# A change to a kernel

A Trainium2 kernel in raw Bass. Each change is traced through the code before it is run; then its result is given, and at the end why.

## The inputs

From the reference program:

~~~python
D_MODEL = 1024
BATCH = 1
SEQ = 256
DEPTH = 2
MEM_LEN = 256
HEAD_DIM = 64
ROPE_THETA = 10000.0
NORM_EPS = 1e-6
BLOCK = 128
SWA_HEADS = 8
SWA_KV_HEADS = 2
SWA_WINDOW = 128
MLA_HEADS = 8
MLA_Q_RANK = 384
MLA_KV_RANK = 256
MLA_NOPE_DIM = 64
MLA_ROPE_DIM = 32
MLA_V_DIM = 64
A_Q = SWA_HEADS * HEAD_DIM
A_KV = SWA_KV_HEADS * HEAD_DIM
EVEN_IN = A_Q + 2 * A_KV + MLA_Q_RANK + MLA_KV_RANK + MLA_ROPE_DIM
EVEN_SPLITS = [A_Q, A_Q + A_KV, A_Q + 2 * A_KV, A_Q + 2 * A_KV + MLA_Q_RANK,
               A_Q + 2 * A_KV + MLA_Q_RANK + MLA_KV_RANK]
EVEN_OUT = SWA_HEADS * HEAD_DIM + MLA_HEADS * MLA_V_DIM
DIL_HEADS = D_MODEL // HEAD_DIM
DIL_PATTERNS = ((128, 1), (512, 4), (2048, 16))
X_HEADS = 4
X_HEAD_DIM = 128
FFN_HIDDEN = -(-8 * D_MODEL // (3 * 256)) * 256
GRID_W = 64
CTX_LEN = 256
EPS = 1e-6
POOL_WINDOWS = (2, 4, 8, 16)
POOL_GROUPS = 4
POOL_GROUP_DIM = D_MODEL // 16
POOL_WIDTH = POOL_GROUPS * POOL_GROUP_DIM
SGU_CHUNK = 128
SGU_HEADS = 4
NA_KH = 8
def setup_inputs(seed=0):
    out = dict(first_inputs(seed))
    for name, value in second_inputs(seed + 1).items():
        if name != "x":
            out[name + "_2"] = value
    return out
def setup_inputs(seed=0):
    import zlib
    import numpy as np
    out = dict(_drawn_inputs(seed))
    spreads = {}
    factors = {'l0_mix_norm': 8.0,
     'l0_sinks': 7.463,
     'l0_q_norm': 8.0,
     'l0_kv_norm': 8.0,
     'l0_x_norm': 8.0,
     'l0_mem_norm': 8.0,
     'l0_ffn_norm': 6.231,
     'l1_mix_norm': 8.0,
     'l1_x_norm': 8.0,
     'l1_mem_norm': 8.0,
     'l1_ffn_norm': 6.571,
     'ctx_2': 21.48,
     'pool_scale_2': 2.708,
     'na_rpb_2': 7.528,
     'c_ctx_2': 8.0}
    for name, (base, spread) in spreads.items():
        noise = np.random.default_rng([zlib.crc32(name.encode()), seed]).standard_normal(out[name].shape)
        drawn = base * np.exp(spread * noise) if base else spread * noise
        out[name] = jnp.asarray(drawn.astype(out[name].dtype))
    for name, factor in factors.items():
        out[name] = (out[name] * factor).astype(out[name].dtype)
    return out
~~~

## The kernel

This version passes the check below. Parts that the changes do not touch are left out, as marked.

~~~python
from contextlib import ExitStack
import numpy as np
import concourse.bass as bass
from concourse import mybir
F32 = mybir.dt.float32
F32R = mybir.dt.float32r
I32 = mybir.dt.int32
ACT = mybir.ActivationFunctionType
ALU = mybir.AluOpType
AX = mybir.AxisListType
P = 128
D = 1024
KD = D // P
S = 256
# ... lines 15 to 17 left out
SWA_H, MLA_H, DIL_H, X_H, NA_H = 8, 8, 16, 4, 8
FFN1 = 2816
FFN2 = 4096
BANK = 512
# ... lines 22 to 24 left out
CONST_COLS = {}
# ... lines 26 to 33 left out
VEC_A = [("l0_mix_norm", 8), ("l0_x_norm", 8), ("l0_mem_norm", 8), ("l0_ffn_norm", 8),
# ... lines 35 to 41 left out
        at = base
# ... lines 43 to 47 left out
def constants():
    c = np.zeros((P, NCONST), np.float32)
    def put(name, a):
        lo, hi = CONST_COLS[name]
# ... lines 52 to 88 left out
    spread = np.zeros((P, 4, P))
# ... lines 90 to 93 left out
def masks():
# ... lines 95 to 103 left out
    return np.ascontiguousarray(m.reshape(P, 3 * BANK)).astype(np.float32)
def pool_matrices():
    t = np.arange(S)
    a = np.zeros((4, S, S))
    for g, w in enumerate((2, 4, 8, 16)):
        lo, hi = np.clip(t - w // 2, 0, S), np.clip(t + w - w // 2, 0, S)
        inside = (t[:, None] >= lo[None, :]) & (t[:, None] < hi[None, :])
        a[g] = inside / (hi - lo)[None, :] - np.eye(S)
    a = a.reshape(4, NB, P, S).transpose(2, 1, 0, 3)
    return np.ascontiguousarray(a.reshape(P, NB * 4 * S)).astype(np.float32)
def build(nc, A, out):
    vcol = vec_columns()
    ctx = ExitStack()
    with ctx:
        def sb(name, shape, dt=F32):
            return ctx.enter_context(nc.sbuf_tensor(name, shape, dt))
        def sem(name):
            return ctx.enter_context(nc.semaphore(name))
        XC = sb("resid", [P, KD, 2 * S])
# ... lines 123 to 128 left out
        BIAS = sb("bias", [P, NB, NA_H, S])
        MASK = sb("mask", [P, 3 * BANK])
        CST = sb("cst", [P, NCONST])
        ROPE = sb("rope", [P, 4, S])
        SM = sb("scores", [P, 4, BANK])
        RSTD = sb("rstd", [P, 2 * S])
        PT = sb("probs_t", [P, 2, 2, BANK])
        VEC = sb("vec", [P, 256])
        MODC = sb("mod", [P, 96, 2])
        MGAIN = sb("mgain", [P, 2, KD, 2])
        SILC = sb("silc", [P, KD, 32])
        SINK = sb("sink", [P, 2, SWA_H])
        STAT = sb("stat", [P, 6, 8])
# ... lines 142 to 150 stand in the diff
        RROW2 = bass.AP(tensor=RROW.tensor, offset=RROW.offset, ap=[list(RROW.ap[0]), [0, 2], [1, S]])
        SKEW = nc.dram_tensor("skew", [2, 120, 64, 127], F32, kind="Internal").ap()
        def const(name, rows=P):
            lo, hi = CONST_COLS[name]
            return CST[0:rows, lo:hi]
        ident, ones = const("ident"), const("ones")
        row_of_two = [bass.AP(tensor=ident.tensor, offset=ident.offset + e, ap=[[ident.ap[0][0], 2], [0, 64]])
                      for e in range(2)]
        def view(t, base, shape, p0=0, p1=P):
# ... lines 160 to 167 left out
            return bass.AP(tensor=t[:].tensor, offset=p0 * n + base, ap=[[n, p1 - p0]] + dims)
        TMP = view(PT, 2 * BANK, (2, BANK))
        def wk(base, *shape, **kw):
            return view(WK, base, shape, **kw)
        class Pair:
            def __init__(self, high, low):
                self.high, self.low = high, low
            def tokens(self, lo, hi):
                return Pair(self.high[:, :, lo:hi], self.low[:, :, lo:hi])
            def tiles(self, lo, hi):
                return Pair(self.high[:, lo:hi, :], self.low[:, lo:hi, :])
# ... lines 179 to 244 left out
        def part(src, base, n, at=0):
# ... lines 246 to 361 left out
        pieces, raw_at, landed, after, arrivals = {}, {}, {}, {}, []
# ... lines 363 to 383 left out
        def two_blocks(q, k, mask, v, dst, dv, h, sink=None, past=False):
            lo = 64 * (h % 2) if dv == 64 else 0
# ... lines 386 to 453 left out
        root_done = sem("root_done")
        gain_done = sem("gain_done")
        spread_done = sem("spread_done")
        val_done = sem("val_done")
# ... lines 458 to 536 left out
        def _(pe):
            st = {"phase": 0, "acc": 0, "unit": 0, "split": 0, "task": 0, "sq": 0, "freed": 0, "store": 0,
                  "pair": 0, "rope": 0, "spread": 0, "steps": 0}
            mm = nc.tensor.matmul
# ... lines 541 to 619 left out
            def turned(w, cols, src, kt, T, M=P, ready=None):
# ... lines 621 to 669 left out
            def columns():
# ... lines 671 to 675 left out
                for c in range(4):
                    ins = nc.tensor.transpose(cols_bank[p][:, P * c:P * c + P], RSTD[:, P * c:P * c + P], ident)
                ins.then_inc(cols_full, 1)
            def late_rows(q):
# ... lines 680 to 682 left out
                for s in range(vectors(q)):
                    for j in range(4):
                        ins = mm(PSO[32 * j:32 * j + 32, S * s:S * s + S], ones[:, 0:32],
                                 mod_sum(q, s)[:, S * j:S * j + S], start=True, stop=True)
                ins.then_inc(mod_summed, 1)
            def late_columns(q):
# ... lines 689 to 691 left out
                for c in range(2 * vectors(q)):
                    ins = nc.tensor.transpose(PSS[1][:, P * c:P * c + P], RSTD[:, P * c:P * c + P], ident)
# ... lines 694 to 702 left out
            def mean_square(sq, nt, T, busy=0):
                b, w = bank(), T // 4
                for k in range(nt):
                    if k == nt - 2:
                        keep_busy(busy, PSO)
                    st["sq"] += 1
                    pe.wait_ge(sq_done, st["sq"])
                    for j in range(4):
# ... lines 711 to 716 stand in the diff
                st["spread"] += 1
                pe.wait_ge(root_done, st["spread"])
                for j in range(4):
                    ins = mm(dst[:, to + w * j:to + w * j + w], sel[:, P * j:P * j + P], RSTD[:, at:at + w],
                             start=True, stop=True)
                if column:
                    for j in range(4):
                        lo = w * (j % 2)
                        ins = mm(dst[lo:lo + w, T + j // 2:T + j // 2 + 1], RSTD[:, at:at + w], sel[:, P * j:P * j + 1],
                                 start=True, stop=True)
                ins.then_inc(spread_done, 1)
            def keep_busy(n, spare):
                for _ in range(n):
                    nc.tensor.transpose(spare[:, 0:P], ident, ident)
            def copied(g):
                pe.wait_ge(acc_free[g % 4], g // 4 + 1)
            def rotate(raw, rot, name, g):
                copied(g)
                for r in raw:
# ... lines 736 to 739 left out
                    for j in range(r.shape[1]):
                        ins = mm(b[p0:p0 + n, S * j:S * j + S], rot[p0:p0 + n, p0:p0 + n], r[:, j, :],
                                 start=True, stop=True)
                    ins.then_inc(acc_full, 1)
            def attention(tasks, mods=0, lead=None, tail=None, keys=None, ropes=None, late=None, busy={}):
# ... lines 745 to 748 left out
                def scores(j):
# ... lines 750 to 752 left out
                    for n in range(2):
                        for e in range(2):
                            q, k, at = tasks[2 * j + e]["scores"][n]
                            ins = mm(PSS[e][:, at:at + k.shape[1]], q, k, start=True, stop=True)
# ... lines 757 to 768 left out
                def output(j):
# ... lines 770 to 774 left out
                    for n in range(kb):
                        for e in range(2):
                            t = tasks[2 * j + e]
                            lo, dv, c = t["at"]
                            v, at, w, to = t["sums"][n]
# ... lines 780 to 785 left out
                pe.wait_ge(rope_done, turned_by if ropes is None else ropes)
# ... lines 787 to 848 left out
            def turn_out(u, g):
# ... lines 850 to 854 left out
                for k in (2 * u, 2 * u + 1):
                    if u == 3:
                        copied(g + k - (KD - 1))
                    for t in range(NB):
                        ins = nc.tensor.transpose(OUT_T[t][k // 4][:, P * (k % 4):P * (k % 4) + P],
                                                  XC[:, k, P * t:P * t + P], ident)
                ins.then_inc(turned_out, 1)
            def last_product(src, step):
                x, far = src.tokens(0, S), src.tokens(S, 2 * S)
                four = [P * j for j in range(4)]
                wa, a = grid(take(4, 512), 4, 512), st["split"] - 1
                turned(wa, four, x, 4, S)
                step()
                wb, b = grid(take(4, 512), 4, 512), st["split"] - 1
                turned(wb, four, x, 4, S)
                step()
                turned(wa, four[0:2], far, 4, S)
                mean_square(sq_half[0], KD, S)
                acc = bank()
                for j in range(2):
                    c = slice(P * (2 + j), P * (3 + j))
# ... lines 876 to 878 left out
                    if j == 0:
                        spread(S)
                ins.then_inc(acc_full, 1)
                split_free[a] = (acc_full, st["acc"])
                turned(wb, four[0:2], far, 4, S)
                late_rows(5)
                turned(wb, four[2:4], far, 4, S)
# ... lines 886 to 897 left out
                    ins.then_inc(acc_full, 1)
            def by_head_tile(n):
# ... lines 900 to 906 stand in the diff
            b = bank()
# ... lines 908 to 916 stand in the diff
                if l == 0:
                    project(1, at_pair, ready=ready)
                    pe.wait_ge(mem_in, 16)
                    turn_in(nat[1])
# ... lines 921 to 927 stand in the diff
                    b = bank()
                    for t in range(NB):
                        c = slice(P * t, P * t + P)
# ... lines 931 to 940 left out
                    for m in range(2):
                        c = slice(P * m, P * m + P)
# ... lines 943 to 945 left out
                        if m == 0:
                            spread(S)
# ... lines 948 to 950 left out
                    rotate(swa_raw, const("rot64"), "swa", st["acc"] - 3)
# ... lines 952 to 954 left out
                    turned(w, [96 * h for h in range(4)], cqn, 3, S, M=96)
                    mean_square(sq_ckv, 2, S)
                    turned(w, [96 * h for h in range(4, 6)], cqn, 3, S, M=96)
                    used()
                    spread(S, at=S)
                    turned(grid(take(3, 192), 3, 192), [0, 96], cqn, 3, S, M=96)
                    used()
                    heads = lambda x, k: x[:, k, :].rearrange("p (h d) -> p h d", h=8)[:, :, 64:128]
                    def mla_lead():
                        wh, wl = w = grid(take(2, 1024), 2, 1024)
                        need(st["store"])
                        turned(w, [P * h for h in range(8)], ckvn, 2, S)
                        rotate(mla_raw, const("rot_mla"), "mla", st["acc"] - 5)
                        for t in range(NB):
                            c = slice(P * t, P * t + P)
# ... lines 970 to 977 left out
                else:
                    out = []
                    for i in range(10):
# ... lines 981 to 983 left out
                        else:
                            values(1)
# ... lines 986 to 992 stand in the diff
                    attention(dil_tasks, MODS, lead=lambda: values(1), tail=heads_product, busy={(1, "scores"): 5, (1, "second"): 6})
                pe.wait_ge(cols_free, st["pair"])
                side_by_side(3, ot)
# ... lines 996 to 1002 stand in the diff
                project(2, ot, m=4, kt=4, ready=by_head_tile(4))
                ready = one_by_one()
# ... lines 1005 to 1009 left out
                for kind, c in ffn_turns:
                    tiles = FFN_CHUNKS[c][1]
                    if kind == "in" and c == 0:
# ... lines 1013 to 1019 stand in the diff
                    if kind == "in":
                        st["store"] += tiles // 2
                        done[c] = st["store"]
                    else:
                        need(done[c])
# ... lines 1025 to 1031 stand in the diff
                            side_by_side(4, hidden(c, S), kt=tiles)
            for l in range(2):
                T = 2 * S if l == 0 else S
                blocks = list(range(T // P))
                if l == 0:
# ... lines 1037 to 1041 left out
                    b = bank()
                    for j, t in enumerate((2, 3)):
                        ins = product(b[:, 256 * j:256 * j + 256],
# ... lines 1045 to 1051 stand in the diff
                    straight(wb, 256, at_pair, KD, [0, 1])
                    split_free[bb] = (acc_full, st["acc"])
                    mean_square(sq_last, KD, S)
# ... lines 1055 to 1064 left out
                if l == 0:
                    spread(S, at=P, dst=PSO, to=0)
# ... lines 1067 to 1071 left out
                for s in range(T // S):
                    b = bank()
                    for i in range(2):
                        for t in range(NB):
                            for e in range(2):
                                g = 2 * i + e
                                ins = mm(b[64 * e:64 * e + 64, S * i:S * i + S], pn[:, NB * s + t, 64 * g:64 * g + 64],
                                         pool_a[:, t, g, :], start=t == 0, stop=t == 1)
                    ins.then_inc(acc_full, 1)
                if l:
                    spread(S, at=S)
                for s in range(T // S):
# ... lines 1084 to 1086 left out
                    for i in range(2):
                        ins = mm(b[:, S * i:S * i + S], wpool[:, i, :], po[:, i, S * s:S * s + S], start=True, stop=True)
                    ins.then_inc(acc_full, 1)
                pe.wait_ge(ln_done, 4 if l == 0 else 6)
                for s in range(T // S):
# ... lines 1092 to 1094 left out
                    for i in range(2):
                        for c in range(NB):
                            for e in range(2):
                                h, at = 2 * i + e, S * i + P * c
                                ins = mm(b[64 * e:64 * e + 64, at:at + P], vs[:, NB * s + c, 64 * h:64 * h + 64],
# ... lines 1100 to 1102 left out
                for i in range(5):
# ... lines 1104 to 1109 left out
                    if i:
                        rotate(na_raw(T)[i - 1:i], const("rot_axial"), f"na{l}",
                               st["acc"] - 1 - (len(banks(2, T)) if i < 2 else 2))
                gates = []
                def gate_tail(stores):
                    gates.append(take(8, P))
                    turned(grid(gates[0], 8, P), [0], at_pair, KD, T)
# ... lines 1117 to 1122 left out
                for src, kt in ((pot(T), 2), (sot(T), 2), (ot_na(T), 4)):
                    for m in range(KD):
# ... lines 1125 to 1129 left out
                        else:
                            w = take(8, P)
                            turned(grid(w, 8, P), [0], at_pair, KD, T)
                        turned(grid(w, kt, P, base=8 * P), [0], src, kt, T)
# ... lines 1134 to 1136 left out
                if l:
                    side_by_side(4, merged(T), ready=lambda k: base + k + 1)
# ... lines 1139 to 1147 stand in the diff
                if l == 0:
                    tables_free.append(st["split"] + 8)
# ... lines 1150 to 1156 left out
                for kind, c in ffn2_turns(T):
                    if kind == "in":
# ... lines 1159 to 1165 left out
                        st["store"] += tiles * T // BANK
# ... lines 1167 to 1186 left out
        def _(pool):
# ... lines 1188 to 1204 left out
            def rope(raw, cosv, name):
                for g, r in zip(rotated[name], raw):
                    pool.wait_ge(acc_full, g + 1)
                    nc.gpsimd.tensor_tensor(r, r, cosv(r), ALU.mult).then_inc(rot_done, 1)
                    st["rot"] += 1
                    pool.wait_ge(rot_done, st["rot"])
            def attention(tasks, lead=None):
                slots, first = prob_slots(tasks), st["task"]
                for n, t in enumerate(tasks):
# ... lines 1214 to 1217 left out
                    nc.gpsimd.tensor_scalar(p, p, STAT[:, n % len(slots), 6:7], None, ALU.mult).then_inc(p_done, 1)
                st["task"] += len(tasks)
            def bias(l):
# ... lines 1221 to 1230 left out
                for i in range(NB * NA_H):
                    pool.wait_ge(w_low, split_pieces[bias_split[l] + i])
                    row = BIAS[:, i // NA_H, i % NA_H, :]
                    nc.gpsimd.tensor_tensor(row, row, win, ALU.add).then_inc(bias_done, 1)
# ... lines 1235 to 1251 left out
        def _(act):
# ... lines 1253 to 1303 left out
            def residual_squares(units, sq, T, gain=None):
# ... lines 1305 to 1307 left out
                for u in range(units):
                    if u < units - 1:
                        split()
                    for i in range(n * u // units, n * (u + 1) // units):
                        g = st["acc"] + i
                        act.wait_ge(acc_free[g % 4], g // 4 + 1)
                        for k in range(KD * i // n, KD * (i + 1) // n):
                            nc.scalar.activation(sq[:, k, 0:T], XC[:, k, 0:T], ACT.Square,
                                                 scale=1.0 if gain is None else gain[:, k:k + 1]).then_inc(sq_done, 1)
                st["acc"] += n
            def half_squares(s, g, k0):
                act.wait_ge(acc_free[g % 4], g // 4 + 1)
                for k in (k0, k0 + 1):
                    nc.scalar.activation(sq_half[s][:, k, :], XC[:, k, S * s:S * s + S], ACT.Square).then_inc(sq_done, 1)
            def gained_highs(units, gain, n=4):
                nc.scalar.activation(SCRATCH[:, st["roots"] % 11:st["roots"] % 11 + 1], EPSC[:], ACT.Sqrt)
                st["roots"] += 1
                for u in range(units):
                    if u < units - 1:
                        split()
                    for i in range(n * u // units, n * (u + 1) // units):
# ... lines 1329 to 1331 left out
                        for k in tiles:
                            st["store"] += 1
                            nc.scalar.activation(at_pair.high[:, k, 0:S], XC[:, k, 0:S], ACT.Copy,
                                                 scale=VEC[:, gain + k:gain + k + 1]).then_inc(high_done, 1)
                        for k in tiles:
                            nc.scalar.activation(sq1[:, k, :], XC[:, k, 0:S], ACT.Square).then_inc(sq_done, 1)
# ... lines 1338 to 1423 left out
            def late_copy(q):
# ... lines 1425 to 1428 left out
                nc.scalar.activation(RSTD[:, 0:n], PSO[:, 0:n], ACT.Copy).then_inc(late_copied, 1)
# ... lines 1430 to 1433 left out
            def modulation_rows(upto):
                while st["pair"] < upto:
# ... lines 1436 to 1438 left out
                    nc.scalar.activation(RSTD[:], pair_bank[p][:], ACT.Copy).then_inc(rows_copied, 1)
# ... lines 1440 to 1448 left out
            nc.scalar.activation(VEC[:, 128:244], b[:, 128:244], ACT.Copy).then_inc(free, 1)
# ... lines 1450 to 1455 left out
            for l in range(2):
                if l == 0:
# ... lines 1458 to 1465 left out
                    nc.scalar.activation(ROOTED, VEC[:, f:f + KD], ACT.Square).then_inc(gain_done, 1)
# ... lines 1467 to 1560 left out
                for kind, c in ffn_turns:
# ... lines 1562 to 1594 left out
                    elif l and (kind, c) == ffn_turns[2]:
                        st["acc"] += 8
                        split(2)
                        for k in range(KD):
                            nc.scalar.activation(sq_ctx[:, k, :], XC[:, k, S:2 * S], ACT.Square).then_inc(sq_done, 1)
# ... lines 1600 to 1604 left out
            for l in range(2):
                T = 2 * S if l == 0 else S
                if l == 0:
# ... lines 1608 to 1611 left out
                    for k in range(KD):
                        nc.scalar.activation(sq_last[:, k, :], XC[:, k, 0:S], ACT.Square).then_inc(sq_done, 1)
# ... lines 1614 to 1678 left out
                for kind, c in ffn2_turns(T):
# ... lines 1680 to 1697 left out
                    else:
                        if l and (kind, c) == ffn2_turns(T)[-1]:
# ... lines 1700 to 1712 left out
                            for j in range(2):
                                y = out_nat[:, 1, BANK * j:BANK * j + BANK]
                                nc.scalar.activation(y, y, ACT.Copy, scale=RCOL[:, 1:2]).then_inc(fin_out, 1)
                                act.wait_ge(fin_out, j + 1)
                                act.dma_start(out[0, P:2 * P, BANK * j:BANK * j + BANK], y).then_inc(out_sem, 16)
# ... lines 1718 to 1746 left out
            act.wait_ge(out_sem, 32)
            assert st["split"] == len(split_ids)
# ... lines 1749 to 1755 stand in the diff
            BIG = 3.0e38
            def link(ins):
                st["chain"] += 1
                ins.then_inc(chain["dve"], 1)
                dve.wait_ge(chain["dve"], st["chain"])
            def bank():
# ... lines 1762 to 1764 left out
                return PSACC[g % 4], acc_free[g % 4]
            def own(free):
                dve.wait_ge(free, (st["acc"] - 1) // 4 + 1)
            def split_piece(s, n):
# ... lines 1769 to 1772 left out
                r, c = raw_at[u, n], slice(w0, w0 + nw)
# ... lines 1774 to 1784 left out
            def tmp_like(i, d):
                return view(PT, BANK * (2 + i % 2), tuple(d.shape[1:]))
            def low():
# ... lines 1788 to 1790 left out
                if shifts is None:
# ... lines 1792 to 1808 left out
            def inverted(T, at=0):
                g = st["acc"]
                st["acc"] += 1
# ... lines 1812 to 1825 stand in the diff
                for n, d in enumerate(dsts):
                    if lead is not None and n == 2:
                        lead()
                    if halfway is not None and 2 * n == len(dsts) + 1:
                        flush()
                        halfway()
# ... lines 1832 to 1839 stand in the diff
                flush()
            def gain_tiles(src, dsts, T, gain, at=0):
                k = 0
                for d in dsts:
# ... lines 1844 to 1862 stand in the diff
                m = 48 * l + 24 * which + 8
                for s in range(1 if l and which else 2):
                    link(V.scalar_tensor_tensor(MGAIN[:, which, :, s], MODC[:, m:m + 8, s], 1.0,
                                                VEC[:, gcol:gcol + 8], ALU.add, ALU.mult))
            def mod_tiles(l, which, dsts, T, s0=0, k=0, hold=False):
                for d in dsts:
                    i = room()
                    t = tmp_like(i, d.high)
# ... lines 1871 to 1878 stand in the diff
                    k += d.high.shape[1]
# ... lines 1880 to 1886 stand in the diff
                    st["store"] += 1
                    dve.wait_ge(high_done, st["store"])
                    V.scalar_tensor_tensor(at_pair.low[:, k, 0:S], XC[:, k, 0:S], VEC[:, gain + k:gain + k + 1],
# ... lines 1890 to 1899 stand in the diff
                                       ALU.mult).then_inc(acc_free[g % 4], 1)
            def memory(l, lo=0, hi=4):
                gain = vcol[f"l{l}_mem_norm"]
                for n, d in list(enumerate(mem_chunks()))[lo:hi]:
                    i = room()
                    t = tmp_like(i, d.high)
                    for j in range(2):
                        k = 2 * n + j
                        ins = V.tensor_scalar(t[:, j, :], memn[:, k, :], VEC[:, gain + k:gain + k + 1], None, ALU.mult)
# ... lines 1909 to 1917 left out
            def modulation(upto):
                while st["mod"] < upto:
# ... lines 1920 to 1923 left out
                    bias = VEC[:, bm:bm + 4]
# ... lines 1925 to 1928 left out
                    V.tensor_tensor(new, new, bass.AP(tensor=bias.tensor, offset=bias.offset,
                                                      ap=[list(bias.ap[0]), list(bias.ap[1]), [0, 2]]), ALU.add)
            late_ops = [(n, i, s) for n, (q, j, kt) in enumerate(late_mods) for i in range(kt) for s in range(vectors(q))]
            def late_op():
                n, i, s = late_ops[st["added"]]
# ... lines 1934 to 1941 left out
                else:
                    dve.wait_ge(mod_added, st["added"] - vectors(q) + 1)
# ... lines 1944 to 1959 left out
            def turned(ins):
                st["turned"] += 1
                ins.then_inc(rope_done, 1)
                dve.wait_ge(rope_done, st["turned"])
            def key_turned():
                b, free = bank()
                V.tensor_tensor(kr_turned[:, 0, :], b[64:96, 0:S], sin_mla(kr)[:, 0, :], ALU.mult).then_inc(free, 1)
# ... lines 1967 to 1972 left out
            def rope(raw, sinv):
                dve.wait_ge(stored, st["store"])
                for i, r in enumerate(raw):
# ... lines 1976 to 1980 left out
                    V.tensor_tensor(tmp, rot, sinv(r), ALU.mult).then_inc(free, 1)
# ... lines 1982 to 1985 left out
            def final_tiles(u):
# ... lines 1987 to 1989 left out
                for t in (1, 0):
# ... lines 1991 to 1993 left out
                    V.tensor_tensor(out_nat[:, t, c], OUT_T[t][u // 2][:, S * (u % 2):S * (u % 2) + S], out_gain[:, c],
                                    ALU.mult).then_inc(fin_y, 1)
            def first_halves(dst):
                for j in range(2):
                    b, free = bank()
                    st["relu"] += 1
                    dve.wait_ge(relu_done, st["relu"])
# ... lines 2001 to 2039 left out
            def attention(tasks, mods=0, lead=None, both=False, between=()):
# ... lines 2041 to 2066 left out
                def inverse(n):
# ... lines 2068 to 2075 left out
                    if both:
                        p = slots[n % len(slots)][:, 0:S]
                        V.tensor_scalar(p, p, stat[:, 6:7], None, ALU.mult).then_inc(p_done, 1)
                    p, c = slots[n % len(slots)][:, S:2 * S], 5 + t["nq"]
                    V.tensor_scalar(p, p, stat[:, c:c + 1], None, ALU.mult).then_inc(p_done_dve, 1)
# ... lines 2081 to 2116 left out
            def angle(i):
                if i == 0:
                    dve.wait_ge(const_in, 32)
                    link(V.tensor_copy(posf, SM[:, 2, 0:S].bitcast(I32)))
                f = const("freq64" if i < 2 else "freq_mla")
                ang = ROPE[:, i, :]
                quarter = 0.25 if i % 2 else 0.0
                link(V.tensor_scalar(ang, posf, f, None, ALU.mult))
                link(V.tensor_scalar(turns, ang, float(1 / (2 * np.pi)), quarter, ALU.mult, ALU.add))
                link(V.tensor_scalar(turns, turns, MAGIC, None, ALU.add))
                link(V.tensor_scalar(turns, turns, MAGIC, None, ALU.subtract))
                for c in (C1, C2, C3):
                    link(V.scalar_tensor_tensor(ang, turns, -c, ang, ALU.mult, ALU.add))
                if i % 2:
                    link(V.tensor_scalar(ang, ang, float(np.pi / 2), None, ALU.add))
                link(V.tensor_scalar(ang, ang, 3.1415925, -3.1415925, ALU.min, ALU.max))
                if i == 3:
                    V.tensor_copy(STAT[:, 0, 0:1], ROPE[:, 0, 0:1]).then_inc(angles, 1)
            for k in range(KD):
                g = st["acc"] + k // 2
                dve.wait_ge(acc_free[g % 4], g // 4 + 1)
                V.tensor_tensor(sq_x[:, k, :], XC[:, k, 0:S], XC[:, k, 0:S], ALU.mult).then_inc(sq_done, 1)
            st["acc"] += 5
            for l in range(2):
# ... lines 2141 to 2147 stand in the diff
                    angle(0)
                    split()
# ... lines 2150 to 2161 left out
                    V.tensor_scalar(SINK[:, 1, :], SINK[:, 0, :], -1.0, None, ALU.mult)
                    st["acc"] += 8
                    rstd(S)
# ... lines 2165 to 2173 left out
                    rstd(S, S)
# ... lines 2175 to 2214 left out
                gain = vcol[f"l{l}_ffn_norm"]
# ... lines 2216 to 2223 left out
                for kind, c in ffn_turns:
                    tiles = FFN_CHUNKS[c][1]
                    if kind == "in":
                        for m in range(0, tiles, 2):
# ... lines 2228 to 2235 left out
                            V.tensor_tensor(gate, gate, RROW2, ALU.mult).then_inc(gate_scaled, 1)
                            split()
                            dve.wait_ge(gated, st["sig"])
                            link(V.tensor_tensor(gate, gate, RROW2, ALU.mult))
# ... lines 2240 to 2243 left out
                            V.tensor_tensor(up, raw_gate, up, ALU.mult).then_inc(val_done, 1)
# ... lines 2245 to 2248 left out
                    else:
# ... lines 2250 to 2252 left out
                        if l and (kind, c) == ffn_turns[2]:
                            f = vcol["final_norm"]
                            mod_gain(0, 0)
                            link(V.tensor_tensor(MGAIN[:, 0, :, 0], MGAIN[:, 0, :, 0], VEC[:, f:f + KD], ALU.mult))
                        raw = l == 0 and (kind, c) == ffn_turns[-1]
                        for m in banks(8, S):
# ... lines 2259 to 2262 left out
                            if raw and m[0]:
                                gained_low([m[0] - 2, m[0] - 1], vcol["l1_mix_norm"])
# ... lines 2265 to 2271 stand in the diff
                        if raw:
                            gained_low([KD - 2, KD - 1], vcol["l1_mix_norm"])
            split()
            for l in range(2):
# ... lines 2276 to 2282 stand in the diff
                    inverted(S, P)
                else:
# ... lines 2285 to 2290 left out
                for b in range(nb):
                    link(V.bn_stats(BN[:, b, 0:6], vs[:, b, :]))
                    V.bn_aggr(BN[:, b, 6:8], BN[:, b, 0:6]).then_inc(bn_done, 1)
                dve.wait_ge(ln_root, l + 1)
                link(V.reciprocal(BN[:, 0:nb, 8], BN[:, 0:nb, 8]))
                for b in range(nb):
                    V.tensor_scalar(vs[:, b, :], vs[:, b, :], BN[:, b, 6:7], BN[:, b, 8:9], ALU.subtract,
                                    ALU.mult).then_inc(ln_done, 1)
                if l == 0:
                    split()
                    f = vcol["final_norm"]
                    spreaded()
                    for k in range(KD):
                        ins = V.scalar_tensor_tensor(XC[:, k, 0:S], XC[:, k, 0:S], VEC[:, f + k:f + k + 1], PSO[:, 0:S],
                                                     ALU.mult, ALU.mult)
                    link(ins)
# ... lines 2307 to 2312 left out
                for s in range(T // S):
# ... lines 2314 to 2316 left out
                    V.tensor_scalar(t[:, 0, :], b[:, 0:S], VEC[:, ps:ps + 1], None, ALU.mult)
                    V.tensor_scalar(t[:, 1, :], b[:, S:2 * S], VEC[:, ps + 1:ps + 2], None, ALU.mult).then_inc(free, 1)
                    pending.append((i, pot(T).tokens(S * s, S * s + S), None))
                if l:
                    spreaded()
                    mod_tiles(1, 0, mem_chunks()[0:2], S, 1, 0)
                for s in range(T // S):
# ... lines 2324 to 2326 left out
                    V.tensor_tensor(TMP[:, i % 2, :].rearrange("p (a n) -> p a n", a=2),
                                    b[:, 0:BANK].rearrange("p (a n) -> p a n", a=2),
                                    u_t(T)[:, :, c], ALU.mult).then_inc(free, 1)
# ... lines 2330 to 2343 left out
                for b3 in range(3):
                    for m in range(KD):
# ... lines 2346 to 2357 left out
                        V.tensor_tensor(tmp if b3 else y, SM[:, i % 2, 0:T], b[:, 0:T], ALU.mult).then_inc(free, 1)
# ... lines 2359 to 2381 left out
                for kind, c in ffn2_turns(T):
                    if kind == "in":
                        for m in range(0, tiles, 2):
# ... lines 2385 to 2393 left out
                            for n in banks(2, T) if l == 0 else ():
                                b, free = bank()
                                st["relu"] += 1
                                dve.wait_ge(relu_done, st["relu"])
# ... lines 2398 to 2449 left out
            for j in range(2):
# ... lines 2451 to 2453 left out
                V.tensor_scalar(y, y, RCOL[:, 0:1], None, ALU.mult).then_inc(fin_half, 1)
            assert st["split"] == len(split_ids)
        @block.sync
        def _(sp):
            def rows(name):
                return A[name][0].rearrange("(b p) d -> p b d", p=P)
            def small_tables(l):
# ... lines 2461 to 2463 left out
                for g in range(4):
                    lo = 64 * (g % 2)
                    sp.dma_start(wpool[lo:lo + 64, g // 2, lo:lo + 64], A["w_pool_2"][l, g]).then_inc(b2_in, 16)
# ... lines 2467 to 2492 left out
            row = sum(first[:[v for v, r in VEC_A].index("final_g_2")])
# ... lines 2494 to 2520 left out
~~~

## The check

Each version is built for the chip and then run in the instruction-level simulator with its race detector on. The run must end, and the outputs must be finite and agree with the reference within bounds. A version can fail by a data race, a semaphore race, a deadlock, NaN or inf, wrong values, a read of memory that it has not written, or a refusal by the build. The simulator fills memory that was never written with NaN and refuses most reads of bytes that still belong to an earlier tile.

## Change 1, to the kernel above

~~~diff
--- before.py
+++ after.py
@@ -142,9 +142,10 @@
         EPSC = sb("eps", [P, 1])
         BN = sb("bn", [P, 4, 10])
         PSACC = [ctx.enter_context(nc.psum_tensor(f"acc{i}", [P, BANK], F32)) for i in range(4)]
-        PSS = [ctx.enter_context(nc.psum_tensor(f"pss{i}", [P, BANK], F32)) for i in range(2)]
-        PST = ctx.enter_context(nc.psum_tensor("pst", [P, BANK], F32))
-        PSO = ctx.enter_context(nc.psum_tensor("pso", [P, BANK], F32))
+        PSB = ctx.enter_context(nc.psum_tensor("psb", [P, 4 * BANK], F32))
+        PSS = [PSB[:, 0:BANK], PSB[:, BANK:2 * BANK]]
+        PST, PSO = PSB[:, 2 * BANK:3 * BANK], PSB[:, 3 * BANK:4 * BANK]
+        IDLE = PSO[:, 3 * P:4 * P]
         SCRATCH = VEC[:, 117:128]
         ROOTED, EPS2, RCOL = VEC[:, 244:252], VEC[:, 252:253], VEC[:, 253:255]
         RROW = SM[:, 2, 0:S]
@@ -711,6 +712,19 @@
                         ins = mm(b[32 * j:32 * j + 32, 0:w], ones[:, 0:32], sq[:, k, w * j:w * j + w],
                                  start=k == 0, stop=k == nt - 1)
                 ins.then_inc(acc_full, 1)
+            def spread_four(T, at=0, column=False):
+                w, sel = T // 4, const("spread")
+                st["spread"] += 1
+                pe.wait_ge(root_done, st["spread"])
+                for j in range(4):
+                    q, to = slice(32 * j, 32 * j + 32), BANK * j + at // 4
+                    ins = mm(PSB[:, to:to + w], sel[q, P * j:P * j + P], RSTD[q, at:at + w], start=True, stop=True)
+                if column:
+                    for j in range(4):
+                        lo = w * (j % 2)
+                        ins = mm(PST[lo:lo + w, T + j // 2:T + j // 2 + 1], RSTD[:, at:at + w], sel[:, P * j:P * j + 1],
+                                 start=True, stop=True)
+                ins.then_inc(spread_done, 1)
             def spread(T, at=0, dst=PST, to=None, column=False):
                 w, sel = T // 4, const("spread")
                 to = at if to is None else to
@@ -900,7 +914,7 @@
                 base = st["store"] - n
                 return lambda k: base + k + 1
             pe.wait_ge(ident_in, 16)
-            keep_busy(6, PSO)
+            keep_busy(6, IDLE)
             pe.wait_ge(x_in, 16)
             turn_in(nat[0])
             pe.wait_ge(first_in, 16 * FIRST)
@@ -908,9 +922,9 @@
             nc.tensor.transpose(b[:, 0:117], raw_vec[0:117, 0, :], ident[0:117, 0:117])
             nc.tensor.transpose(b[:, 128:244], raw_vec[0:116, 1, :], ident[0:116, 0:116]).then_inc(acc_full, 1)
             mean_square(sq_x, KD, S)
-            keep_busy(8, PSO)
-            spread(S)
-            keep_busy(14, PSO)
+            keep_busy(8, IDLE)
+            spread_four(S)
+            keep_busy(14, IDLE)
             for l in range(2):
                 ready = one_by_one() if l else by_tile(S)
                 st["store"] += 4
@@ -921,7 +935,7 @@
                     project(1, at_pair)
                     mean_square(sq_x, KD, S)
                     project(1, at_pair)
-                    spread(S, at=S)
+                    spread_four(S, at=S)
                     pe.wait_ge(ctx_in, 16)
                     turn_in(nat[2])
                     wh, wl = w = grid(take(8, 160), 8, 160)
@@ -986,7 +1000,7 @@
                         if i == 0:
                             mean_square(sq1, KD, S)
                         elif i == 1:
-                            spread(S, column=True)
+                            spread_four(S, column=True)
                         else:
                             rotate(dil_raw[i - 2:i - 1], const("rot64"), "dil", out[i - 2])
                     values(1)
@@ -996,7 +1010,7 @@
                 project(1, at_pair.tokens(S, 2 * S))
                 mean_square(sq1, KD, S)
                 project(1, at_pair.tokens(S, 2 * S))
-                spread(S)
+                spread_four(S)
                 values(1, blocks=(2, 3))
                 project(2, at_pair, ready=by_tile(S))
                 attention(x_tasks, lead=lambda: values(1, blocks=(2, 3)), keys=st["acc"] - 2, busy={(2, "turn"): 15})
@@ -1013,7 +1027,7 @@
                         side_by_side(1, at_pair, ready=ready)
                         mean_square(sq1, KD, S)
                         side_by_side(1, at_pair)
-                        spread(S)
+                        spread_four(S)
                         side_by_side(tiles - 2, at_pair)
                     elif kind == "in":
                         side_by_side(tiles, at_pair)
@@ -1025,7 +1039,7 @@
                         if l and (kind, c) == ffn_turns[-2]:
                             mean_square(sq_ctx, KD, S)
                             project(1, hidden(c, S), kt=tiles)
-                            spread(S, at=S)
+                            spread_four(S, at=S)
                             project(3, hidden(c, S), kt=tiles)
                             st["store"] += 4
                         else:
@@ -1045,7 +1059,7 @@
                                       [((at_pair.high[:, k, P * t:P * t + P], at_pair.low[:, k, P * t:P * t + P]),
                                         (wb[0][:, k, :], wb[1][:, k, :])) for k in range(KD)])
                         if j == 0:
-                            spread(S)
+                            spread_four(S)
                     ins.then_inc(acc_full, 1)
                     straight(wa, 256, at_pair, KD, [0, 1], by_tile(S))
                     split_free[a] = (acc_full, st["acc"])
@@ -1139,9 +1153,9 @@
                 else:
                     project(4, merged(T), T, ready=lambda k: base + k + 1)
                 mean_square(sq2 if T == 2 * S else sq1, KD, T, busy=5)
-                keep_busy(12 if T == 2 * S else 8, PSO)
-                spread(T)
-                keep_busy(24 if T == 2 * S else 14, PSO)
+                keep_busy(12 if T == 2 * S else 8, IDLE)
+                spread_four(T)
+                keep_busy(28 if T == 2 * S else 18, IDLE)
                 ready = by_tile(T)
                 tiles = 2048 // T
                 done = {}
@@ -1749,7 +1763,7 @@
         @block.vector
         def _(dve):
             st = {"phase": 0, "chain": 0, "acc": 0, "task": 0, "rot": 0, "sig": 0, "split": 0, "store": 0, "mod": 0,
-                  "relu": 0, "turned": 0, "spread": 0, "added": 0, "known": 0}
+                  "relu": 0, "turned": 0, "spread": 0, "added": 0, "known": 0, "four": None}
             go = lambda: fence(dve, st)
             V = nc.vector
             pending = []
@@ -1812,14 +1826,24 @@
                 dve.wait_ge(acc_free[g % 4], g // 4 + 1)
                 w = T // 4
                 V.reciprocal(RSTD[:, at:at + w], RSTD[:, at:at + w]).then_inc(root_done, 1)
-            def spreaded():
+            def row(lo, n):
+                if st["four"] is None:
+                    return PST[:, lo:lo + n]
+                at, w = st["four"]
+                b, a = PSB[:], (lo - at) // w
+                return bass.AP(tensor=b.tensor, offset=b.offset + BANK * a + at // 4,
+                               ap=[list(b.ap[0]), [BANK, n // w], [1, w]])
+            def like(x):
+                return x if st["four"] is None else x.rearrange("p (q c) -> p q c", c=st["four"][1])
+            def spreaded(four=None):
+                st["four"] = four
                 st["spread"] += 1
                 dve.wait_ge(spread_done, st["spread"])
-            def rstd(T, at=0):
+            def rstd(T, at=0, four=False):
                 inverted(T, at)
-                spreaded()
+                spreaded((at, T // 4) if four else None)
             def norm(src, dsts, T, gain, at=0, halfway=None):
-                rstd(T, at)
+                rstd(T, at, True)
                 norm_tiles(src, dsts, T, gain, at, halfway)
             def norm_tiles(src, dsts, T, gain, at=0, halfway=None, lead=None):
                 k = 0
@@ -1832,8 +1856,8 @@
                     i = room()
                     t = tmp_like(i, d.high)
                     for j in range(d.high.shape[1]):
-                        ins = V.scalar_tensor_tensor(t[:, j, :], src[:, k, 0:T], VEC[:, gain + k:gain + k + 1],
-                                                     PST[:, at:at + T], ALU.mult, ALU.mult)
+                        ins = V.scalar_tensor_tensor(like(t[:, j, :]), like(src[:, k, 0:T]),
+                                                     VEC[:, gain + k:gain + k + 1], row(at, T), ALU.mult, ALU.mult)
                         k += 1
                     ins.then_inc(val_done, 1)
                     pending.append((i, d, None))
@@ -1844,19 +1868,19 @@
                     i = room()
                     t = tmp_like(i, d.high)
                     for j in range(d.high.shape[1]):
-                        ins = V.scalar_tensor_tensor(t[:, j, :], src[:, k, 0:T], VEC[:, gain + k:gain + k + 1],
-                                                     PST[:, at:at + T], ALU.mult, ALU.mult)
+                        ins = V.scalar_tensor_tensor(like(t[:, j, :]), like(src[:, k, 0:T]),
+                                                     VEC[:, gain + k:gain + k + 1], row(at, T), ALU.mult, ALU.mult)
                         k += 1
                     ins.then_inc(val_done, 1)
                     pending.append((i, d, None))
             def plain_norm(src, dst, gain=None, at=0):
-                rstd(S, at)
+                rstd(S, at, True)
                 for k in range(KD):
                     if gain is None:
-                        ins = V.tensor_tensor(dst[:, k, :], src[:, k, 0:S], PST[:, at:at + S], ALU.mult)
+                        ins = V.tensor_tensor(like(dst[:, k, :]), like(src[:, k, 0:S]), row(at, S), ALU.mult)
                     else:
-                        ins = V.scalar_tensor_tensor(dst[:, k, :], src[:, k, 0:S], VEC[:, gain + k:gain + k + 1],
-                                                     PST[:, at:at + S], ALU.mult, ALU.mult)
+                        ins = V.scalar_tensor_tensor(like(dst[:, k, :]), like(src[:, k, 0:S]),
+                                                     VEC[:, gain + k:gain + k + 1], row(at, S), ALU.mult, ALU.mult)
                 link(ins)
             def mod_gain(l, which):
                 gcol = vcol[f"norm{which + 1}_g_2"] + 8 * l
@@ -1871,8 +1895,9 @@
                     parts = [(k + j, j, s) for j in range(d.high.shape[1]) for s in range(T // S)]
                     for kk, j, s in parts:
                         c, x = slice(S * s, S * s + S), slice(S * (s + s0), S * (s + s0) + S)
-                        ins = V.scalar_tensor_tensor(t[:, j, c], XC[:, kk, x], MGAIN[:, which, kk, s + s0:s + s0 + 1],
-                                                     PST[:, x], ALU.mult, ALU.mult)
+                        ins = V.scalar_tensor_tensor(like(t[:, j, c]), like(XC[:, kk, x]),
+                                                     MGAIN[:, which, kk, s + s0:s + s0 + 1], row(S * (s + s0), S),
+                                                     ALU.mult, ALU.mult)
                     ins.then_inc(val_done, 1)
                     pending.append((i, d, [(j, slice(S * s, S * s + S),
                                             MODC[:, 48 * l + 24 * which + kk, s + s0:s + s0 + 1]) for kk, j, s in parts]))
@@ -1880,7 +1905,7 @@
                 if not hold:
                     flush()
             def mod_norm(l, which, T):
-                rstd(T)
+                rstd(T, four=True)
                 mod_tiles(l, which, norm_chunks(T), T)
             def gained_low(m, gain):
                 for k in m:
@@ -1890,10 +1915,10 @@
                                            at_pair.high[:, k, 0:S].bitcast(F32), ALU.mult, ALU.subtract)\
                         .then_inc(stored, 1)
             def rooted_row(column=False):
-                spreaded()
+                spreaded((0, S // 4))
                 if column:
                     link(V.tensor_copy(RCOL, PST[:, S:S + 2]))
-                link(V.tensor_copy(RROW, PST[:, 0:S]))
+                link(V.tensor_copy(like(RROW), row(0, S)))
             def times_row(dst, g, scale=1.0):
                 dve.wait_ge(acc_full, g + 1)
                 V.scalar_tensor_tensor(dst, PSACC[g % 4][:].rearrange("p (a n) -> p a n", a=2), scale, RROW2, ALU.mult,
@@ -2141,7 +2166,7 @@
                 if l == 0:
                     inverted(S)
                     split_piece(0, 0)
-                    spreaded()
+                    spreaded((0, S // 4))
                     norm_tiles(XC, norm_chunks(S), S, vcol["l0_mix_norm"], lead=lambda: split_piece(0, 1))
                     st["split"] += 1
                     split()
@@ -2265,7 +2290,7 @@
                             if m[0] < 6 or (kind, c) != ffn_turns[-1]:
                                 split()
                             if early and m[0] == 2:
-                                spreaded()
+                                spreaded((S, S // 4))
                             if early and m[0] >= 2:
                                 n = m[0] // 2 - 1
                                 mod_tiles(0, 0, mem_chunks()[n:n + 1 if n < 2 else 4], S, 1, 2 * n)
@@ -2276,7 +2301,7 @@
                 T = 2 * S if l == 0 else S
                 if l == 0:
                     st["acc"] += 1
-                    rstd(S)
+                    rstd(S, four=True)
                     mod_tiles(0, 0, norm_chunks(S), S)
                     split(2)
                     st["acc"] += 3
~~~

### Trace

1. The diff, in order.
 - Allocation: `PSS[0]`, `PSS[1]`, `PST`, `PSO` become slices of one tensor `PSB`, banks 0 to 3 of it; `IDLE` is columns 384 to 511 of `PSO`.
 - `spread_four`: four K=32 matmuls, one bank each, and an optional column part in `PST`; semaphores `root_done`, `spread_done`.
 - Start: `keep_busy` goes to `IDLE`, `spread` becomes `spread_four`.
 - Eight more sites take `spread_four`, one with `column=True`, two with `at=S`, one with `T`.
 - Tail of the mixer in the second model: `IDLE`, and counts 24/14 become 28/18.
 - Vector: `st["four"]`, `row`, `like`, `spreaded(four)`, `rstd(..., four)`.
 - Readers `norm_tiles`, `gain_tiles`, `plain_norm`, `mod_tiles`, `rooted_row` use `row` and `like`.
 - `inverted`/`spreaded` pairs at three more sites carry the layout.

2. Allocation. The four old tensors are 512 fp32 each, one 2 KiB bank. `PSB` is 2048 fp32, 8 KiB, four banks; with `PSACC` the total is eight banks, 16 KiB, as before. If the start is bank-aligned, slice `k` is exactly one bank. `PSS[e][:, at:...]`, `PST[:, ...]` and `PSO[:, ...]` are slices of access patterns, so the printed uses hold.

3. `spread_four` indices, T=256, at=0. w=64. For j=0 the operands are `sel[0:32, 0:128]` and `RSTD[0:32, 0:64]`, output `PSB[:, 0:64]`. For j=2, rows 64 to 95, output columns 1024 to 1087. For j=3, rows 96 to 127, output 1536 to 1599, which is `PSO` columns 0 to 63. With T=512, w=128 and `PSO` takes 0 to 127. With at=256, `to` is 512j+64, so `PSO` takes 64 to 127.
 Does cutting K to 32 drop a term? `mean_square` puts quarter j of the row sum on partitions 32j to 32j+31, through `b[32 * j:32 * j + 32, 0:w]`. The useful rows for quarter j lie in that quadrant. The fill of `spread` is on left-out lines 90 to 93; the printed writer of the sums agrees with the quadrant slice.

4. Do the four row tiles collide? The Trainium skill's PSUM page says that different row tiles may not write one bank at the same time. Here j and the bank advance together, so each row tile has a bank of its own. The column part writes `PST` at columns 256 and 257 with all 128 rows. It uses the row groups of the earlier tiles, and the skill's tensor engine page has matmuls start and finish in program order. Its `start=True` clears bits only; no group is open there, so the data in `PST` stays.

5. Reader shapes. `row(0, 256)` with four=(0, 64): a=0, pattern [512, 4], [1, 64]; this meets banks 0 to 3 at columns 0 to 63. `like` turns 256 columns into 4 by 64, matching. For T=512, `row(256, 256)`: a=2, n//w=2, bank 2 and bank 3, 128 columns each; right. For four=(256, 64), `row(256, 256)`: a=0, offset 64, matching `to`. One Vector instruction that reads several PSUM banks is allowed on trn2 by the skill's advanced page. Only one tensor input is in PSUM. `RCOL` still reads `PST[:, S:S + 2]`, where the column part writes.

6. Are the layouts paired? The old `spread(S)` in the MLA part meets plain `rstd(S)` and `rstd(S, S)`. `spread(S, at=P, dst=PSO, to=0)` and `spread(S, at=S)` in the second model meet `spreaded()`, which sets `four` to None, so `row` gives `PST[:, lo:lo + n]`. `rstd(S, four=True)` meets line 1062's `spread_four(S)`. `spreaded((S, S // 4))` meets `spread_four(S, at=S)`. The counts of `spread_done` stay one per call on both sides. These agree.

7. Can a later PE write to `PSS` reach a bank while Vector still reads the row? In the cross attention, `project(2, at_pair, ready=by_tile(S))` waits for stored tiles, made after the row reads, and scores follow. In the dilated path the row is copied to `RROW` before the Vector ropes that the attention waits on through `rope_done`. Those orders hold in the printed lines. Users of `PSO` in the late modulation are partly left out, so nothing is concluded there.

8. `keep_busy` after the spread. The PE order at the start is `spread_four(S)`, then `keep_busy(14, IDLE)`. Each call is `nc.tensor.transpose(spare[:, 0:P], ident, ident)`, writing all 128 partitions of `PSO` columns 384 to 511. The loop has no wait.
 Vector: `spreaded((0, S // 4))` waits on `spread_done`, incremented by the last spread matmul, and then `norm_tiles` runs `scalar_tensor_tensor` with `row(at, T)`, whose fourth run is `PSO` columns 0 to 63 on all partitions.
 Is any order set between the 14 transposes and that read? `spread_done` comes before both. The next PE wait comes after the transposes. Vector waits on nothing that the transposes raise. So they are unordered.

9. Do disjoint columns save it? Bytes differ: 0 to 63 against 384 to 511. The skill's PSUM page says that two engines on one bank and quadrant at once raise the collision error even at disjoint columns, and names a TensorE write against a VectorE read. Earlier the row was in `PST` and the spare writes in `PSO`, two banks. Now bank 3 of `PSB` holds both. The overlap is near certain: 14 transposes of 128 columns run straight after the spread, while Vector runs eight products that each read bank 3.

10. The same pair recurs at the tail: `spread_four(T)` then `keep_busy(28 ..., IDLE)`, with `mod_tiles` reading bank 3 through `row(S, S)` for T=512 or `row(0, S)` for T=256. The `keep_busy` calls before the spread are harmless, being earlier on the PE queue than the write that releases Vector.

11. Weighing. Indices, layouts, semaphore counts and operand rules agree. The remaining fault is the unordered PE write and Vector read in one PSUM bank, met first in the opening norm. Values would be right in bytes, so a checker that looks at bytes alone would let it pass; one that looks at banks stops there. The forecast is a bank conflict.

Verdict before the run: it fails with a data race (chance of passing: 36 in 100).

### Result

The version failed with a data race.

~~~text
PsumBankConflict: PSUM bank conflict (core 0): DVE READ(psb) and the earlier PE WRITE(psb) both use PSUM bank 7, partitions 0-31, and nothing orders them: the earlier instruction is PE instruction #82 and engine DVE is only synchronized with PE instructions through #68.
Prior Instruction I-147 :  PE Matmult out=[dt.float32@psb_set+1920:[[2048, 128], [1, 128]]] in=[dt.float32@cst_set:[[1922, 128], [1, 128]], dt.float32@cst_set:[[1922, 128], [1, 128]]] start_tensor_calc=True stop_tensor_calc=True is_transpose=True tile_size=(128, 128) tile_position=(0, 0) 
Current Instruction I-16959 : DVE TensorScalarPtr wait:S[spread_done]>=1 out=[dt.float32@probs_t_set+1024:[[2048, 128], [1, 256]]] in=[dt.float32@resid_set:[[4096, 128], [1, 256]], dt.float32@vec_set:[[256, 128], [1, 1]], dt.float32@psb_set:[[2048, 128], [512, 4], [1, 64]]] op0=AluOpType.mult reverse0=False op1=AluOpType.mult reverse1=False apply_transpose=False is_tensor_scalar_addr=False is_scalar_tensor_tensor=True is_tensor_tensor_scan=False negate_second_output=False  update:S[val_done]++1
~~~

## Trying a fix

Steps 8 and 9 found this; step 10 names the tail site. PE #82 is the last of 14 transposes after spread matmul #68; `psb_set+1920` is 1536 + 384, bank 7. The spare needs a bank outside `PSB`; the mean-square bank is already released through `root_done`.

~~~diff
--- before.py
+++ after.py
@@ -925,5 +925,5 @@
             keep_busy(8, IDLE)
             spread_four(S)
-            keep_busy(14, IDLE)
+            keep_busy(14, PSACC[(st["acc"] - 1) % 4])
             for l in range(2):
                 ready = one_by_one() if l else by_tile(S)
@@ -1156,5 +1156,5 @@
                 keep_busy(12 if T == 2 * S else 8, IDLE)
                 spread_four(T)
-                keep_busy(28 if T == 2 * S else 18, IDLE)
+                keep_busy(28 if T == 2 * S else 18, PSACC[(st["acc"] - 1) % 4])
                 ready = by_tile(T)
                 tiles = 2048 // T
~~~

The idle transposes after both spreads now leave every `PSB` bank alone. Vector waits for `acc_free` of the sum bank before raising `root_done`, which the spread awaits, so that bank has no reader left. Later users follow on the PE queue, and no semaphore count moves. The main risk is another conflict that the first stop hid: `late_rows` or left-out attention lines may write `PSS` or `PSO` beside a row read. Chance of passing: 64 in 100.

The patched version passed the check.

The run confirms that the check accepts both hunks together, not on a chip. It proves neither hunk alone. The patch cures the pair by moving the later transposes off `PSB` and adds no wait. It gives up only `IDLE` as their target; the counts stay. That `st["acc"] - 1` names the sum bank, and that its reader has released it, rests partly on left-out lines: `bank()` and the reading side. The left-out `busy` calls in `attention` are another place to look at.

## Why change 1 failed

The deciding rule is that two engines on one PSUM bank and quadrant must be ordered, disjoint columns included. It comes from the check's message and from the PSUM page of the Trainium skill.

In the passing kernel the row was in `PST` and the spare writes in `PSO`, separate banks.

A chip would be harmed if the accesses overlap in time: the page gives the collision error and mostly wrong data for the reader.

The trace in hindsight. Steps 8 and 9 decided it, and they hold.

Step 1 is false in "Eight more sites take `spread_four`": after the opening one the diff has seven, eight in all.

Step 6's claim that the counts agree rests partly on left-out lines, since the reader of `spread(S)` in `last_product` is not printed. Step 7's two orders do too, though it says that they hold in the printed lines: no call of `rooted_row` is shown, and neither `by_tile` nor the Vector side of the cross attention is printed.

Step 10's second site was not reached by the failing run, but the patched version changes it too. The patched version keeps the column part of step 4 and the layouts of step 5, and the check accepted them.

To carry over. When a result is spread over more PSUM banks, list every access by another engine that nothing orders with its writer or reader, idle transposes included, and compare banks and quadrants rather than columns.
